# A change to a kernel

A Trainium2 kernel in raw Bass. Each change is traced through the code before it is run; then its result is given, and at the end why.

## The inputs

From the reference program:

~~~python
D_MODEL = 1024
BATCH = 1
SEQ = 128
DEPTH = 2
DEC_BATCH = 1
DEC_SEQ = 256
PAST_LEN = 128
GRID_W = 64
HA = 4
DHA = 64
A_W = HA * 2 * DHA
POOL_WINDOWS = (2, 4, 8, 16)
POOL_G = 4
POOL_GC = 128
POOL_W = POOL_G * POOL_GC
HC = 8
KVC = 2
REPC = HC // KVC
DHC = 64
WINDOW = 128
C_W = HC * DHC
N_BRANCH = 3
BRANCH_W = 512
QBLK = 128
SPLITS = (A_W, A_W, A_W, POOL_W, C_W, KVC * DHC, KVC * DHC)
IN_W = sum(SPLITS)
ROPE_BASE = 10000.0
ROT_HALF = 32
D_FF = 2816
N_EXP = 8
TOP_K = 2
D_FF_E = 1408
N_DENSE = (DEPTH + 1) // 2
N_MOE = DEPTH // 2
EPS = 1e-6
NEG_INF = -1e30
kernel_name = "hybrid_diffusion_prefix_step"
F32 = jnp.float32
_drawn_inputs = setup_inputs
def setup_inputs(seed: int = 0) -> dict:
    key = jax.random.key(seed)
    ks = iter(jax.random.split(key, 40))
    def nrm(shape, scale=1.0):
        return jax.random.normal(next(ks), shape, F32) * scale
    def gain(shape):
        return 1.0 + nrm(shape, 0.05)
    D = D_MODEL
    return {
        "x_prompt": nrm((BATCH, SEQ, D)),
        "x_sample": nrm((DEC_BATCH, DEC_SEQ, D)),
        "cache_diff_k": nrm((DEC_BATCH, DEPTH, PAST_LEN, HA, 2, DHA)),
        "cache_diff_v": nrm((DEC_BATCH, DEPTH, PAST_LEN, HA, 2 * DHA)),
        "cache_win_k": nrm((DEC_BATCH, DEPTH, PAST_LEN, KVC, DHC)),
        "cache_win_v": nrm((DEC_BATCH, DEPTH, PAST_LEN, KVC, DHC)),
        "c": nrm((DEC_BATCH, D)),
        "c_ctx": nrm((D,)),
        "w_ada": nrm((DEPTH, D, 6 * D), 0.5 * D ** -0.5),
        "b_ada": nrm((DEPTH, 6 * D), 0.01),
        "norm1_g": gain((DEPTH, D)),
        "norm2_g": gain((DEPTH, D)),
        "w_in": nrm((DEPTH, D, IN_W), D ** -0.5),
        "w_gate": nrm((DEPTH, D, N_BRANCH * D), D ** -0.5),
        "lam_p": nrm((DEPTH, 4, DHA), 0.1),
        "subln_g": gain((DEPTH, 2 * DHA)),
        "w_pool": nrm((DEPTH, POOL_G, POOL_GC, POOL_GC), POOL_GC ** -0.5),
        "pool_scale": gain((DEPTH, POOL_W)),
        "sink": nrm((DEPTH, HC), 0.5),
        "w_branch": nrm((DEPTH, N_BRANCH, BRANCH_W, D), BRANCH_W ** -0.5),
        "w_out": nrm((DEPTH, D, D), D ** -0.5),
        "w_ff_gate": nrm((N_DENSE, D, D_FF), D ** -0.5),
        "w_ff_up": nrm((N_DENSE, D, D_FF), D ** -0.5),
        "w_ff_down": nrm((N_DENSE, D_FF, D), D_FF ** -0.5),
        "w_router": nrm((N_MOE, D, N_EXP), D ** -0.5),
        "w_ex_gate": nrm((N_MOE, N_EXP, D, D_FF_E), D ** -0.5),
        "w_ex_up": nrm((N_MOE, N_EXP, D, D_FF_E), D ** -0.5),
        "w_ex_down": nrm((N_MOE, N_EXP, D_FF_E, D), D_FF_E ** -0.5),
        "final_g": gain((D,)),
    }
def setup_inputs(seed=0):
    import zlib
    import numpy as np
    out = dict(_drawn_inputs(seed))
    spreads = {}
    factors = {'cache_win_k': 3.122,
     'cache_win_v': 3.073,
     'b_ada': 2.898,
     'subln_g': 4.454,
     'pool_scale': 4.079,
     'sink': 22.681,
     'norm2_g': 2.674}
    for name, (base, spread) in spreads.items():
        noise = np.random.default_rng([zlib.crc32(name.encode()), seed]).standard_normal(out[name].shape)
        drawn = base * np.exp(spread * noise) if base else spread * noise
        out[name] = __import__('jax').numpy.asarray(drawn.astype(out[name].dtype))
    for name, factor in factors.items():
        out[name] = (out[name] * factor).astype(out[name].dtype)
    return out
~~~

## The kernel

This version passes the check below. Parts that the changes do not touch are left out, as marked.

~~~python
import math
from contextlib import ExitStack
import numpy as np
import concourse.bass as bass
from concourse import mybir
F32 = mybir.dt.float32
F32R = mybir.dt.float32r
ALU = mybir.AluOpType
ACT = mybir.ActivationFunctionType
X = mybir.AxisListType.X
P = 128
D = 1024
KD = D // P
DEPTH = 2
BLK = 3
T = BLK * P
GRID_W = 64
HA, DHA = 4, 64
HC, KVC, DHC = 8, 2, 64
# ... lines 20 to 29 left out
N_EXP = 8
N_HALF = D_FF // F_U
MAX_TASKS = N_EXP + (2 * T - 1) // (P + 1)
RING = 3
SLOT = 16 * P
# ... lines 35 to 40 left out
MRAW = 6
# ... lines 42 to 48 left out
N_ADA = 6 * D // P
ADA_SLOTS = (8, 4, 8, 7, 6, 6)
ADA_FROM = (0, 8, 12, 26, 36, 42, 20, 33)
GAP1, GAP2 = 6, 7
GAP_SLOTS = {GAP1: 6, GAP2: 3}
# ... lines 54 to 63 left out
SQS = (1, 2, 2 + N_HALF, 3 + N_HALF)
SQ0 = (0, 5, 5 + 5 * N_HALF, 10 + 5 * N_HALF)
# ... lines 66 to 72 left out
SH1, SC1, G1, SH2, SC2, G2 = (8 * i for i in range(6))
def shape_constants():
    ident = np.eye(P, dtype=np.float32)
# ... lines 76 to 101 left out
    before = (q[:, None] < q[None, :]).astype(np.float32)
# ... lines 103 to 109 left out
SLOT_COLS = 2 * P + BLK
def prefix_step_kernel(nc, a, outs, const):
    y_prompt, y_sample, new_dk, new_dv, new_wk, new_wv = outs
    ctx = ExitStack()
    with ctx:
        top = [(nc.sbuf_base + 31) // 32 * 32]
        sb_end = nc.sbuf_base + nc.sbuf_bytes_remaining
        def at(name, cols, offset, dt=F32, shape=None):
            return nc.alloc_sbuf_tensor_at(name, [P] + list(shape or [cols]), dt, offset=offset)
        def place(name, shape, dt=F32):
# ... lines 120 to 123 left out
        def sem(name):
            return ctx.enter_context(nc.semaphore(name))
# ... lines 126 to 129 left out
        xT_at = top[0]
        xT = place("xT", [KD, T])
        hhi_at = top[0]
        hhi = place("hhi", [KD, T], F32R)
        hlo_at = top[0]
        hlo = place("hlo", [KD, T], F32R)
        scratch_at = top[0]
        macc = place("macc", [KD, T])
        gbuf_at = top[0]
        gbuf = place("gbuf", [4, T])
        oraw_at = top[0]
        oraw = place("oraw", [4, T])
        ohi_at = top[0]
        ohi = place("ohi", [4, T], F32R)
        olo_at = top[0]
        olo = place("olo", [4, T], F32R)
        rcol = place("rcol", [2, BLK])
        cst = place("cst", [C_POOL])
        ones = place("ones", [P])
        epsc = place("epsc", [1])
        wpool = place("wpool", [4, P])
        wrout = place("wrout", [KD, 32])
# ... lines 152 to 157 left out
        mods = place("mods", [DEPTH, N_ADA, 2])
        amul = place("amul", [DEPTH, 2, KD, 2])
# ... lines 160 to 166 left out
        posx = place("posx", [BLK, N_EXP])
# ... lines 168 to 174 left out
        shared = top[0]
# ... lines 176 to 202 left out
        poolm = at("poolm", POOL_COLS, scratch_at, shape=[4, T + 2 * P])
        hidhi = at("hidhi", KF * T, shared, F32R, [KF, T])
        hidlo = at("hidlo", KF * T, shared + KF * T * 4, F32R, [KF, T])
        sil = at("sil", 2 * T, shared + 2 * KF * T * 4, shape=[2, T])
        val = at("val", 2 * T, shared + 2 * KF * T * 4 + 3072, shape=[2, T])
# ... lines 208 to 214 stand in the diff
        xgl = at("xgl", D, moe_at + 4 * D, F32R, [KD, P])
        xrow = at("xrow", D, moe_at + 8 * D)
        ymax = at("ymax", BLK * D, xT_at, shape=[BLK, D])
        ymin = at("ymin", BLK * D, scratch_at, shape=[BLK, D])
        esil = at("esil", 512, oraw_at)
        lrow = at("lrow", T, oraw_at)
# ... lines 221 to 226 stand in the diff
        owner = at("owner", NQ * N_EXP, gbuf_at + 1536, shape=[NQ, N_EXP])
        by_task = at("by_task", BLK * NQ * N_EXP, gbuf_at + 1536 + 4 * NQ * N_EXP, shape=[BLK, NQ, N_EXP])
        slotc_at = gbuf_at + 1536 + 4 * (BLK + 1) * NQ * N_EXP
        slotc = at("slotc", SLOT_COLS, slotc_at)
# ... lines 231 to 236 left out
        ssum = at("ssum", 2 * T, olo_at + 3072, shape=[2, T])
# ... lines 238 to 242 left out
        ident = cst[:, 0:P]
# ... lines 244 to 246 left out
        ps = ctx.enter_context(nc.psum_tensor("ps", [P, 8, 512], F32))
# ... lines 248 to 255 left out
        res_done, half_done, down_m = sem("res_done"), sem("half_done"), sem("down_m")
        rstd_ready, rms_bc = sem("rstd_ready"), sem("rms_bc")
# ... lines 258 to 260 left out
        sqs_done, mod_done = sem("sqs_done"), sem("mod_done")
        sq_done, ssq_done, xn_done, hf_done = sem("sq_done"), sem("ssq_done"), sem("xn_done"), sem("hf_done")
# ... lines 263 to 266 left out
        layer_in = [sem(f"layer_in{l}") for l in range(DEPTH)]
# ... lines 268 to 277 left out
        merge_top = sem("merge_top")
# ... lines 279 to 285 stand in the diff
        xr_in, xg_tr, xgh_done, xg_ready = sem("xr_in"), sem("xg_tr"), sem("xgh_done"), sem("xg_ready")
        token_part = sem("token_part")
        half_rows, half_high = sem("half_rows"), sem("half_high")
# ... lines 289 to 295 left out
        sil_done, hid_done, unit_done = sem("sil_done"), sem("hid_done"), sem("unit_done")
# ... lines 297 to 302 stand in the diff
        lam_done, lam_sums, chain_p = sem("lam_done"), sem("lam_sums"), sem("chain_p")
        rt_sub, rt_exp, wrout_in = sem("rt_sub"), sem("rt_exp"), sem("wrout_in")
# ... lines 305 to 361 left out
        def sum_bank(i):
            return 0 if i == 2 else 4
# ... lines 364 to 370 left out
        def _(sp):
# ... lines 372 to 487 left out
            last = sp.value_load(tasks[0:1, NQ:NQ + 1], min_val=N_EXP - 1, max_val=MAX_TASKS - 1)
# ... lines 489 to 503 left out
        def _(pool):
# ... lines 505 to 525 left out
            pool.dma_start(wrout[:, :, 0:N_EXP], a["w_router"][0].rearrange("(k p) e -> p k e", p=P)).then_inc(wrout_in, 16)
            pool.wait_ge(res_done, 8)
            for half in range(2):
                pool.dma_start(yd.rearrange("(t p) d -> p t d", p=P)[:, :, 512 * half:512 * half + 512],
                               cst[:, 0:512].unsqueeze(1).to_broadcast([P, MAX_TASKS, 512])).then_inc(yd_out, 16)
            pool.wait_ge(unit_done, 8 + 8 * N_HALF)
            pool.wait_ge(gap_done, sum(GAP_SLOTS.values()))
# ... lines 533 to 542 stand in the diff
                               ).then_inc(rows_in, 16)
            pool.dma_start(rows[:, 2, :], a["final_g"].rearrange("(o d) -> o d", o=1).to_broadcast([P, D])
                           ).then_inc(rows_in, 16)
            def gather(n, col):
                pool.indirect_dma_start(xrow[:, :], None, h2d, bass.IndirectOffsetOnAxis(ap=idxi[:, col:col + 1], axis=0)
                                        ).then_inc(xr_in, 16)
            def store(q):
# ... lines 550 to 555 stand in the diff
            last = pool.value_load(tasks[0:1, NQ:NQ + 1], min_val=N_EXP - 1, max_val=MAX_TASKS - 1)
            with pool.Fori(0, last) as q:
# ... lines 558 to 563 left out
            pool.wait_ge(yd_out, last * 16 + 32)
# ... lines 565 to 572 left out
        def _(pe):
# ... lines 574 to 579 left out
            def ada_product(phase, i):
                n, last, bank = ada_slot(phase, i), ADA_SLOTS[phase] - 1, 7
                if phase == 0:
                    bank, i, last = (7, 3)[i // 2 % 2], i % 2, 1
# ... lines 584 to 590 left out
            def gap_product(phase, i):
                last = GAP_SLOTS[phase] - 1
# ... lines 593 to 612 left out
            def mean_squares(i):
                parts = [ssum[:, 0, :], macc[:, 6, :], macc[:, 7, :]]
                if i == 2:
                    parts[1:1] = [ssum[:, 1, :], macc[:, 4, :], macc[:, 5, :]]
                for n, part in enumerate(parts):
                    left = len(parts) - n
                    if n == 0:
                        pe.wait_ge(sqs_done, SQS[i])
                    elif left <= 4:
                        pe.wait_ge(sq_done, SQ0[i] + (3 if left > 2 else 6 - left))
                    for b in range(BLK):
                        t = slice(b * P, (b + 1) * P)
                        mm = pe.matmul(ps[:, sum_bank(i) + b, 0:1], part[:, t], ones[:, 0:1], start=(n == 0), stop=(left == 1))
                mm.then_inc(ssq_done, 1)
# ... lines 627 to 634 stand in the diff
                                   stop=True)
                mm.then_inc(rms_bc, 1)
# ... lines 637 to 648 stand in the diff
                mm.then_inc(x2_tr, 1)
# ... lines 650 to 804 left out
            def head_squares(l):
                pe.wait_ge(osq_done, l + 1)
                for h in range(4):
                    g = slice(32 * h, 32 * h + 32)
                    mm = pe.matmul(ps[g, 4, 0:T], ones[:, 0:32], osq[:, h, :], start=True, stop=True,
                                   tile_position=(0, 32 * h))
# ... lines 811 to 882 left out
            def out_projection(l):
# ... lines 884 to 886 left out
                for half in range(2):
                    pe.wait_ge(merged_ready, 2 * l + half + 1)
                    for n in first:
# ... lines 890 to 892 left out
                        for j in range(2):
                            for k in range(4 * half, 4 * half + 4):
                                mm = mm3(ps[:, 2 * gate_pair(l, n) + j, 0:T], [y[:, k, j * P:(j + 1) * P] for y in w],
                                         [y[:, k, :] for y in (hhi, hlo)], k == 0, k == KD - 1)
                            if half:
                                mm.then_inc((half_done, mm_done)[j], 1)
                for j in range(2, 4):
                    n = out_slot(l, j)
# ... lines 901 to 932 stand in the diff
                for c in range(1, 4):
                    mm = pe.matmul(ps[:, 6, 0:32], ones[:, :], selz[:, 24 - 8 * c:56 - 8 * c], start=False, stop=(c == 3))
# ... lines 935 to 945 stand in the diff
            def slots_of(n):
                pe.wait_ge(gat_ready, n)
                pe.matmul(ps[:, 7, 0:1], gat[:, 0, :], ones[:, 0:1], start=True, stop=True).then_inc(idx_mm, 1)
# ... lines 949 to 1021 left out
            def experts():
                first_rows()
                pe.wait_ge(pos_ready, 1)
                last = pe.value_load(tasks[0:1, NQ:NQ + 1], min_val=N_EXP - 1, max_val=MAX_TASKS - 1)
# ... lines 1026 to 1112 left out
            for l in range(DEPTH):
# ... lines 1114 to 1118 left out
                branch(l, 1)
# ... lines 1120 to 1127 stand in the diff
                    experts()
        @block.scalar
        def _(act):
# ... lines 1131 to 1170 left out
            def square(m0, m1):
                act.activation(macc[:, m0:m1, :], xT[:, m0:m1, :], ACT.Square).then_inc(sq_done, 1)
            def root(i):
                act.wait_ge(ssq_done, i + 1)
                act.activation(rcol[:, 0, :], ps[:, sum_bank(i):sum_bank(i) + BLK, 0], ACT.Sqrt, scale=1.0 / D, bias=epsc[:, 0:1]).then_inc(rms_done, 1)
            def residual_turned(b):
                act.wait_ge(x2_tr, b + 1)
                act.activation(xtok2[:, b, :], ps[:, 2 * b:2 * b + 2, :].rearrange("p a c -> p (a c)"), copy).then_inc(x2_ev, 1)
            def modulate(i):
# ... lines 1180 to 1187 stand in the diff
                        if p == 2:
                            hi(win_slot(0, 1))
                        if p == 3:
                            act.activation(lamp[:, :, :], lamp[:, :, :], ACT.Exp).then_inc(v_ev, 1)
                            ada_group(3)
                        act.wait_ge(mods_ready, p + 1)
                    single = p == 0 and i in (1, 2)
                    if single:
                        act.wait_ge(mod_done, 4 * i + 1)
                        act.activation(hhi[:, 0, :], macc[:, 0, :], copy).then_inc(first_high, 1)
                    act.wait_ge(xn_done, 4 * i + p + 1)
                    k = 2 * p + single
                    for v, t in ((0, slice(P, T)), (1, slice(0, P))):
                        act.activation(macc[:, k, t], macc[:, k, t], ACT.Identity,
                                       scale=amul[:, l, which, k, v:v + 1],
# ... lines 1203 to 1211 stand in the diff
                    ada_end((GAP1, GAP2)[i - 1])
# ... lines 1213 to 1241 left out
            def turned_evac(l, ti):
# ... lines 1243 to 1245 left out
                if b1 > b0 + 1:
                    dst, scale = (qTA, DHA ** -0.5) if ti == 1 else (qTC, DHC ** -0.5)
# ... lines 1248 to 1278 left out
            def attention(l, kind):
                st0, it0, phase = 24 * l + 12 * kind, 24 * l + 12 * kind, 2 + 2 * l + kind
                def exps(t):
# ... lines 1282 to 1286 left out
                    for m in range(2):
                        x = act.activation(ebuf[:, p, m, k], ps[:, 2 * p + m, c], ACT.Exp,
                                           bias=small[:, p, m:m + 1], accum_out=small[:, p, 2 + m:3 + m])
# ... lines 1290 to 1364 left out
            def expert_hi(s, q):
                n0, m = UNITS_AT[1], s % E_UNIT
                turn = q * (E_UNIT // MRAW * 16) + 16 * (s // MRAW + 1)
                act.wait_ge(mraw_in[m % MRAW], turn)
                act.wait_ge(mm_done, q * E_UNIT + (n0 + s - RING + 1))
                act.activation(whi[:, m % RING, 0:E_USED[m]], mraw[m % MRAW][:, 0:E_USED[m]], copy).then_inc(hi_done, 1)
# ... lines 1371 to 1375 left out
            def expert_task(q, more):
                n0 = UNITS_AT[1]
                for s in range(E_UNIT):
# ... lines 1379 to 1384 left out
                        act.activation(esil[:, 0:CHUNKS[c]], ps[:, 2 * (c % 2), 0:CHUNKS[c]], ACT.Silu).then_inc(esil_done, 1)
# ... lines 1386 to 1391 stand in the diff
                        gathered(q + 2, q * E_UNIT + (n0 + E_GU))
                    if s == E_UNIT - 3 and not more:
                        act.wait_ge(choice_tr, 1)
                        act.activation(gat[:, :, :].rearrange("p b c -> p (b c)"), ps[:, 7, 0:T], copy).then_inc(choice_ready, 1)
# ... lines 1396 to 1405 left out
            def experts():
                act.activation(fin[:, 1, 0:1], epsc[:, :], copy).then_inc(ya_ev, 1)
# ... lines 1408 to 1418 stand in the diff
                    expert_task(q, True)
                expert_task(last, False)
                act.activation(fin[:, 1, 0:1], epsc[:, :], ACT.Sqrt)
                for b in range(BLK):
                    act.wait_ge(fin_x, b + 1)
                    act.activation(ysq[:, :], xtok2[:, b, :], ACT.Square, accum_out=fin[:, 0, b:b + 1]).then_inc(fin_sq, 1)
# ... lines 1425 to 1461 left out
            for l in range(DEPTH):
# ... lines 1463 to 1498 left out
                for half in range(2):
                    k = slice(4 * half, 4 * half + 4)
                    act.wait_ge(mm_done, gate_slot(l, 2, 1, 1) + 1)
                    act.wait_ge(merge_done, 6 * l + 5 + half)
                    act.activation(hhi[:, k, :], macc[:, k, :], copy, scale=0.5).then_inc(mh_done, 1)
# ... lines 1504 to 1509 stand in the diff
                    else:
                        hi(out_slot(l, j + 2))
                    if j:
                        act.wait_ge(res_done, 8 * l + 2 * j)
                        square(2 * j - 2, 2 * j)
                table(ACT.Sqrt)
# ... lines 1516 to 1535 stand in the diff
        def _(dve):
            count = [0]
            def link(ins):
                count[0] += 1
                ins.then_inc(chain_v, 1)
                dve.wait_ge(chain_v, count[0])
            def lo(n):
# ... lines 1543 to 1545 left out
                dve.tensor_tensor(wlo[:, n % RING, :], raw[:, n % RING, :], whi[:, n % RING, :].bitcast(F32),
                                  ALU.subtract).then_inc(lo_done, 1)
            def first_sum(base):
                dve.wait_ge(sq_done, base + 2)
                link(dve.tensor_tensor(ssum[:, :, :], macc[:, 0:2, :], macc[:, 2:4, :], ALU.add))
            def second_sum(base):
                dve.wait_ge(sq_done, base + 3)
                link(dve.tensor_tensor(ssum[:, :, :], ssum[:, :, :], macc[:, 4:6, :], ALU.add))
                dve.tensor_tensor(ssum[:, 0, :], ssum[:, 0, :], ssum[:, 1, :], ALU.add).then_inc(sqs_done, 1)
            def reciprocal_root(i):
                dve.wait_ge(rms_done, i + 1)
                dve.reciprocal(rcol[:, 1, :], rcol[:, 0, :]).then_inc(rstd_ready, 1)
            def scaled(i, p):
                dve.wait_ge(rms_bc, i + 1)
                ch = slice(2 * p, 2 * p + 2)
# ... lines 1561 to 1569 left out
            def first_channel(i):
# ... lines 1571 to 1576 left out
                x.then_inc(mod_done, 1)
                dve.tensor_tensor(macc[:, 1, :], xT[:, 1, :], ps[:, 6, 0:T], ALU.mult).then_inc(xn_done, 1)
                dve.wait_ge(first_high, i)
                dve.tensor_tensor(hlo[:, 0, :], macc[:, 0, :], hhi[:, 0, :].bitcast(F32), ALU.subtract).then_inc(first_ready, 1)
            def h_low(i, p):
                k = slice(2 * p + (p == 0 and i in (1, 2)), 2 * p + 2)
                dve.wait_ge(hf_done, 4 * i + p + 1)
                dve.tensor_tensor(hlo[:, k, :], macc[:, k, :], hhi[:, k, :].bitcast(F32), ALU.subtract).then_inc(h_ready, 1)
            def normalise(i):
                for p in range(4):
                    if p == 0 and i in (1, 2):
                        first_channel(i)
# ... lines 1589 to 1598 stand in the diff
                m = mods[:, l, c0:c1]
# ... lines 1600 to 1608 left out
            def first_modulations(g):
                dve.wait_ge(ada_read, g + 1)
                ch = slice(2 * g, 2 * g + 2)
# ... lines 1612 to 1748 left out
            def residual(l, n, j):
                for c in range(2):
# ... lines 1751 to 1755 left out
                    for v, t in ((0, slice(P, T)), (1, slice(0, P))):
# ... lines 1757 to 1767 stand in the diff
                gt, eq = (rcmp[:, i].rearrange("p b (e j) -> p b e j", e=8) for i in range(2))
                first_wins = tri.rearrange("p (e j) -> p e j", e=8).unsqueeze(1).to_broadcast(pairs)
                dve.tensor_tensor(gt, other, mine, ALU.is_gt)
                link(dve.tensor_tensor(eq, other, mine, ALU.is_equal))
# ... lines 1772 to 1775 left out
                link(dve.tensor_reduce(mx, lg, X, ALU.max))
                dve.tensor_tensor(lg, lg, mx.unsqueeze(2).to_broadcast([P, BLK, 8]), ALU.subtract).then_inc(rt_sub, 1)
# ... lines 1778 to 1785 stand in the diff
                link(dve.tensor_scalar(count, ps[:, 6, 24:32], 2 * P + 0.5, None, ALU.is_gt))
# ... lines 1787 to 1802 left out
                link(dve.tensor_tensor(base, slotc[:, P:P + NQ], base, ALU.subtract))
                link(dve.tensor_scalar(base, base, float(P), 1.0, ALU.mult, ALU.add))
# ... lines 1805 to 1810 stand in the diff
                link(x)
                link(dve.tensor_reduce(posq[:, :, :], by_task[:, :, :, :], X, ALU.add))
                link(dve.tensor_tensor(posq[:, :, :], posq[:, :, :], base.unsqueeze(1).to_broadcast([P, BLK, NQ]),
                                       ALU.subtract))
# ... lines 1815 to 1822 stand in the diff
                dve.wait_ge(rt_exp, 1)
# ... lines 1824 to 1854 left out
            def token_matrix(pos, q):
# ... lines 1856 to 1860 left out
                dve.tensor_tensor(gat[:, 0, :], gat[:, 0, :], gat[:, 1, :], ALU.add).then_inc(token_part, 1)
                dve.wait_ge(token_part, 2 * q + 2)
                dve.tensor_tensor(gat[:, 0, :], gat[:, 0, :], gat[:, 2, :], ALU.add).then_inc(gat_ready, 1)
# ... lines 1864 to 1866 left out
            def gathered_low(n):
# ... lines 1868 to 1878 stand in the diff
                dve.tensor_tensor(wlo[:, m % RING, 0:E_USED[m]], mraw[m % MRAW][:, 0:E_USED[m]],
                                  whi[:, m % RING, 0:E_USED[m]].bitcast(F32), ALU.subtract).then_inc(lo_done, 1)
            def expert_task(q, more):
# ... lines 1882 to 1921 left out
                dve.tensor_copy(ysb[:, 512:D], ps[:, 5, :]).then_inc(yv_ev, 1)
            def experts():
                dve.wait_ge(pos_ready, 1)
                last = dve.value_load(tasks[0:1, NQ:NQ + 1], min_val=N_EXP - 1, max_val=MAX_TASKS - 1)
# ... lines 1926 to 1935 left out
                def scaled(b):
                    dve.wait_ge(fin_std, b + 1)
# ... lines 1938 to 1944 stand in the diff
                    from_rows(b)
# ... lines 1946 to 1948 left out
            def units():
                n0 = UNITS_AT[0]
                for u in range(N_HALF):
                    def unit_lo(s):
                        used = len(DOWN[s - GU]) * D if GU <= s < UNIT else SLOT
                        dve.wait_ge(hi_done, u * UNIT + split_count(n0 + s + 1))
                        dve.tensor_tensor(wlo[:, s % RING, 0:used], raw[:, s % RING, 0:used],
                                          whi[:, s % RING, 0:used].bitcast(F32), ALU.subtract).then_inc(lo_done, 1)
# ... lines 1957 to 1994 left out
            for l in range(DEPTH):
# ... lines 1996 to 2029 left out
                for j in range(4):
# ... lines 2031 to 2034 left out
                    if j == 2:
                        first_sum(SQ0[2 * l + 1])
# ... lines 2037 to 2045 stand in the diff
                    units()
# ... lines 2047 to 2071 left out
~~~

## The check

Each version is built for the chip and then run in the instruction-level simulator with its race detector on. The run must end, and the outputs must be finite and agree with the reference within bounds. A version can fail by a data race, a semaphore race, a deadlock, NaN or inf, wrong values, a read of memory that it has not written, or a refusal by the build. The simulator fills memory that was never written with NaN and refuses most reads of bytes that still belong to an earlier tile.

## Change 1, to the kernel above

~~~diff
--- before.py
+++ after.py
@@ -208,7 +208,14 @@
         mraw = [raw[:, j, :] for j in range(RING)] + [
             at(f"mraw{j}", SLOT, shared + 4 * SLOT * j)[:, :] for j in range(MRAW - RING)]
         rows = at("rows", 3 * D, shared + 4 * SLOT * (MRAW - RING), shape=[3, D])
-        h2tok = at("h2tok", BLK * D, hhi_at, shape=[BLK, D])
+        h2tok = at("h2tok", BLK * D, xT_at, shape=[BLK, D])
+        shrow = at("shrow", 2 * D, ohi_at, shape=[2, D])
+        modrow = at("modrow", 512, oraw_at)
+        over_at = shared + 4 * SLOT * (MRAW - RING) + 12 * D
+        murow = at("murow", 2 * D, over_at, shape=[2, D])
+        wr2 = at("wr2", 2 * KD * 32, over_at + 8 * D, shape=[2, KD, 32])
+        assert over_at + 8 * D + 8 * KD * 32 <= top[0] and ohi_at + 8 * D <= olo_at + 3072
+        hmod = at("hmod", D, scratch_at, shape=[KD, P])
         xtok2 = at("xtok2", BLK * D, hlo_at, shape=[BLK, D])
         moe_at = hhi_at
         xgh = at("xgh", D, moe_at, F32R, [KD, P])
@@ -221,6 +228,10 @@
         ysq = at("ysq", D, oraw_at + 5632)
         evalu = at("evalu", 512, oraw_at + 2048)
         gat = at("gat", T, oraw_at + 4096, shape=[BLK, P])
+        slot1 = at("slot1", P, oraw_at + 2048)
+        prompt = at("prompt", P, oraw_at + 2560)
+        shlog = at("shlog", 2 * N_EXP, oraw_at + 3072, shape=[2, N_EXP])
+        shdiff = at("shdiff", KD, oraw_at + 3200)
         ehh = at("ehh", KF * P, oraw_at + 5632, F32R, [KF, P])
         ehl = at("ehl", KF * P, oraw_at + 5632 + 4 * KF * P, F32R, [KF, P])
         NQ = MAX_TASKS + 2
@@ -279,7 +290,8 @@
         mh_done, merged_ready = sem("mh_done"), sem("merged_ready")
         rt_done, sel_ready = sem("rt_done"), sem("sel_ready")
         mraw_in = [sem(f"mraw_in{j}") for j in range(MRAW)]
-        h2_tr, h2_ev, h2_out, slotc_in, pos_mm = sem("h2_tr"), sem("h2_ev"), sem("h2_out"), sem("slotc_in"), sem("pos_mm")
+        h2_rows, h2_out, slotc_in, pos_mm = sem("h2_rows"), sem("h2_out"), sem("slotc_in"), sem("pos_mm")
+        wr2_ready, sh_mm, half_mod, h_mod = sem("wr2_ready"), sem("sh_mm"), sem("half_mod"), sem("h_mod")
         x2_tr, x2_ev, g2_tr, g2_ready = sem("x2_tr"), sem("x2_ev"), sem("g2_tr"), sem("g2_ready")
         g2_out, rows_in, rt_rows, lrow_ready = sem("g2_out"), sem("rows_in"), sem("rt_rows"), sem("lrow_ready")
         pos_ready, gat_ready, idx_mm, idx_ready = sem("pos_ready"), sem("gat_ready"), sem("idx_mm"), sem("idx_ready")
@@ -297,6 +309,7 @@
         y_out = sem("y_out")
         h2d = nc.dram_tensor("h2d", [T, D], F32).ap()
         g2d = nc.dram_tensor("g2d", [KD, 2 * P], F32).ap()
+        m2d = nc.dram_tensor("m2d", [KD, 4 * P], F32).ap()
         yd = nc.dram_tensor("yd", [MAX_TASKS * P, D], F32).ap()
         chain_v, chain_u, chain_m = sem("chain_v"), sem("chain_u"), sem("chain_m")
         rms_done, orms_done = sem("rms_done"), sem("orms_done")
@@ -533,10 +546,15 @@
             layer_loads(1)
             pool.wait_ge(merge_done, 6 * DEPTH)
             pool.dma_start(slotc[:, :], const[:, C_SLOT:C_SLOT + SLOT_COLS]).then_inc(slotc_in, 16)
-            pool.wait_ge(g2_ready, 1)
+            pool.wait_ge(g2_ready, 2)
+            pool.dma_start(m2d, modrow[0:KD, :]).then_inc(g2_out, 16)
             pool.dma_start(g2d, adarow[0:KD, :]).then_inc(g2_out, 16)
             pool.wait_ge(o_ready, 3 * DEPTH)
-            pool.wait_ge(g2_out, 16)
+            pool.wait_ge(g2_out, 32)
+            for i in (2, 3, 0, 1):
+                pool.dma_start((shrow if i < 2 else murow)[:, i % 2, :].rearrange("p (k c) -> p k c", k=KD),
+                               m2d.rearrange("(o k) (i c) -> i o k c", o=1, i=4)[i].to_broadcast([P, KD, P])
+                               ).then_inc(rows_in, 16)
             for v in range(2):
                 pool.dma_start(rows[:, v, :].rearrange("p (k c) -> p k c", k=KD),
                                g2d.rearrange("(o k) (v c) -> v o k c", o=1, v=2)[v].to_broadcast([P, KD, P])
@@ -550,6 +568,19 @@
                 pool.wait_ge(ya_ev, q + 2)
                 pool.wait_ge(yv_ev, q + 2)
                 pool.dma_start(yd[bass.ds(q * P, P), :], ysb[:, :]).then_inc(yd_out, 16)
+            pool.wait_ge(rows_in, 16 * 7)
+            pool.wait_ge(rstd_ready, 2 * DEPTH)
+            pool.wait_ge(x2_tr, BLK)
+            for b in range(BLK):
+                v = int(b == 0)
+                pool.wait_ge(x2_ev, b + 1)
+                pool.tensor_scalar(h2tok[:, b, :], xtok2[:, b, :], rcol[:, 1, b:b + 1], None, ALU.mult).then_inc(h2_rows, 1)
+                pool.wait_ge(h2_rows, 3 * b + 1)
+                pool.tensor_tensor(h2tok[:, b, :], h2tok[:, b, :], murow[:, v, :], ALU.mult).then_inc(h2_rows, 1)
+                pool.wait_ge(h2_rows, 3 * b + 2)
+                pool.tensor_tensor(h2tok[:, b, :], h2tok[:, b, :], shrow[:, v, :], ALU.add).then_inc(h2_rows, 1)
+            pool.wait_ge(h2_rows, 3 * BLK)
+            pool.dma_start(h2d.rearrange("(b p) d -> p b d", p=P), h2tok[:, :, :]).then_inc(h2_out, 16)
             pool.wait_ge(h2_out, 16)
             pool.wait_ge(yd_out, 32)
             pool.wait_ge(pos_ready, 1)
@@ -627,8 +658,6 @@
                 gap = {1: GAP1, 2: GAP2}.get(i)
                 if gap:
                     gap_product(gap, 0)
-                if i == 3:
-                    residual_turned(0)
                 pe.wait_ge(rstd_ready, i + 1)
                 for b in range(BLK):
                     mm = pe.matmul(ps[:, 6, b * P:(b + 1) * P], rcol[:, 1, b:b + 1].to_broadcast([P, P]), ident, start=True,
@@ -637,12 +666,7 @@
                 if gap:
                     for n in range(1, GAP_SLOTS[gap]):
                         gap_product(gap, n)
-                if i == 3:
-                    for b in (1, 2):
-                        residual_turned(b)
             def residual_turned(b):
-                if b == 0:
-                    pe.wait_ge(res_done, 16)
                 for k in range(KD):
                     mm = pe.transpose(ps[:, 2 * b + k // 4, (k % 4) * P:(k % 4 + 1) * P],
                                       xT[:, k, b * P:(b + 1) * P], ident)
@@ -901,32 +925,57 @@
                     if l == 1 and j == 2:
                         pe.wait_ge(merge_done, 6 * DEPTH)
                         for v in range(2):
+                            pe.transpose(ps[0:KD, 6, v * P:(v + 1) * P], mods[:, 1, SH2:SH2 + KD, v], ident)
+                            pe.transpose(ps[0:KD, 6, (2 + v) * P:(3 + v) * P], amul[:, 1, 1, :, v], ident)
                             mm = pe.transpose(ps[0:KD, 7, v * P:(v + 1) * P], mods[:, 1, G2:G2 + KD, v], ident)
                         mm.then_inc(g2_tr, 1)
+                        pe.wait_ge(wrout_in, 16)
+                        for v in range(2):
+                            for k in range(KD):
+                                mm = pe.matmul(ps[:, 5, v * N_EXP:(v + 1) * N_EXP],
+                                               mods[:, 1, SH2 + k, v:v + 1].to_broadcast([P, P]), wrout[:, k, 0:N_EXP],
+                                               start=(k == 0), stop=(k == KD - 1))
+                        mm.then_inc(sh_mm, 1)
                     pe.wait_ge(lo_done, split_count(n + 1))
                     pe.wait_ge(res_done, 8 * l + 2 * (j - 1))
                     wide(l, n, slot(n, KD), (hhi, hlo))
             def router():
-                pe.wait_ge(wrout_in, 16)
-                for k in range(KD):
-                    if k % 2 == 0:
-                        pe.wait_ge(chain_m, 8 * 3 + k + 2)
-                        pe.wait_ge(mod_done, 4 * 3 + k // 2 + 1)
+                def raw_logits(k):
                     g = 32 * (k % 4)
-                    mm = pe.matmul(ps[g:g + 32, 7, 0:T], wrout[:, k, :], macc[:, k, :], start=(k < 4), stop=(k >= 4),
-                                   tile_position=(0, g))
-                mm.then_inc(rt_rows, 1)
+                    for v, t in ((0, slice(P, T)), (1, slice(0, P))):
+                        mm = pe.matmul(ps[g:g + 32, 7, t], wr2[:, v, k, :], xT[:, k, t], start=(k < 4 and v == 0),
+                                       stop=(k >= 4 and v == 1),
+                                       tile_position=(0, g))
+                    return mm
+                def squares_part(n, last):
+                    for b in range(BLK):
+                        part = (ssum[:, 0, :], macc[:, 6, :], macc[:, 7, :])[n]
+                        mm = pe.matmul(ps[:, sum_bank(3) + b, 0:1], part[:, b * P:(b + 1) * P], ones[:, 0:1], start=(n == 0),
+                                       stop=last)
+                    return mm
+                pe.wait_ge(wr2_ready, 1)
+                pe.wait_ge(g2_ready, 2)
+                pe.wait_ge(res_done, 14)
+                for k in range(6):
+                    raw_logits(k)
+                pe.wait_ge(wr2_ready, 2)
+                pe.wait_ge(sqs_done, SQS[3])
+                squares_part(0, False)
+                raw_logits(6)
+                pe.wait_ge(sq_done, SQ0[3] + 4)
+                squares_part(1, False)
+                pe.wait_ge(res_done, 16)
+                raw_logits(7).then_inc(rt_rows, 1)
+                pe.wait_ge(sq_done, SQ0[3] + 5)
+                squares_part(2, True).then_inc(ssq_done, 1)
                 pe.wait_ge(lrow_ready, 1)
                 for b in range(BLK):
                     mm = pe.matmul(ps[:, 7, T + b * N_EXP:T + (b + 1) * N_EXP], lrow[:, b * P:(b + 1) * P], pick[:, 0:N_EXP],
                                    start=True, stop=True)
                 mm.then_inc(rt_done, 1)
+                pe.wait_ge(rstd_ready, 2 * DEPTH)
                 for b in range(BLK):
-                    pe.wait_ge(x2_ev, b + 1)
-                    for k in range(KD):
-                        mm = pe.transpose(ps[:, 2 * b + k // 4, (k % 4) * P:(k % 4 + 1) * P],
-                                          macc[:, k, b * P:(b + 1) * P], ident)
-                    mm.then_inc(h2_tr, 1)
+                    residual_turned(b)
                 pe.wait_ge(sel_ready, 1)
                 pe.wait_ge(slotc_in, 16)
                 pe.matmul(ps[:, 6, 0:32], slotc[:, 0:P], selz[:, 24:56], start=True, stop=False)
@@ -935,11 +984,12 @@
                 mm.then_inc(pos_mm, 1)
             def first_rows():
                 pe.wait_ge(gat_ready, 1)
-                pe.wait_ge(h2_ev, BLK)
+                pe.wait_ge(x2_ev, BLK)
+                pe.matmul(ps[:, 4, 0:P], ones[:, :], prompt[:, :], start=True, stop=True)
                 for k in range(KD):
                     for b in range(BLK):
-                        mm = pe.matmul(ps[:, 2 + k // 4, (k % 4) * P:(k % 4 + 1) * P], h2tok[:, b, k * P:(k + 1) * P],
-                                       gat[:, b, :], start=(b == 0), stop=(b == BLK - 1))
+                        mm = pe.matmul(ps[:, (2 if b else 0) + k // 4, (k % 4) * P:(k % 4 + 1) * P],
+                                       xtok2[:, b, k * P:(k + 1) * P], gat[:, b, :], start=(b < 2), stop=(b != 1))
                     if k == 3:
                         mm.then_inc(half_rows, 1)
                 mm.then_inc(xg_tr, 1)
@@ -1120,8 +1170,8 @@
                 attention(l, 1)
                 branch(l, 2)
                 out_projection(l)
-                mean_squares(2 * l + 1)
                 if l == 0:
+                    mean_squares(1)
                     units()
                 else:
                     router()
@@ -1180,8 +1230,6 @@
                 l, which = i // 2, i % 2
                 sh = (SH1, SH2)[which]
                 for p in range(4):
-                    if i == 3 and p < 2:
-                        residual_turned(p)
                     if i == 0:
                         if p == 1:
                             ada_group(2)
@@ -1203,9 +1251,8 @@
                                        bias=mods[:, l, sh + k, v:v + 1]).then_inc(chain_m, 1)
                     act.wait_ge(chain_m, 8 * i + 2 * p + 2)
                     act.wait_ge(mod_done, 4 * i + p + 1)
-                    if i < 3:
-                        ch = slice(k, 2 * p + 2)
-                        act.activation(hhi[:, ch, :], macc[:, ch, :], copy).then_inc(hf_done, 1)
+                    ch = slice(k, 2 * p + 2)
+                    act.activation(hhi[:, ch, :], macc[:, ch, :], copy).then_inc(hf_done, 1)
                     if i in (1, 2) and p == 1:
                         ada_rows((GAP1, GAP2)[i - 1])
                 if i in (1, 2):
@@ -1386,6 +1433,7 @@
                     if s in (6, 10, 14):
                         c = (s - 6) // 4
                         act.wait_ge(ht_done, q * 3 + (c + 1))
+                        act.wait_ge(h2_out, 16)
                         act.activation(ehh[:, 4 * c:4 * c + CHUNKS[c] // P, :].rearrange("p k c -> p (k c)"),
                                        ps[:, 6 + c % 2, 0:CHUNKS[c]], copy).then_inc(ehh_done, 1)
                     if s == 13 and more:
@@ -1408,11 +1456,14 @@
                 act.wait_ge(rt_sub, 1)
                 act.activation(rsm[:, :, 8:16], rsm[:, :, 8:16], ACT.Exp).then_inc(rt_exp, 1)
                 expert_hi(2, 0)
-                act.wait_ge(h2_out, 16)
                 for h in range(2):
                     act.wait_ge((half_rows, xg_tr)[h], 1)
-                    act.activation(xgh[:, 4 * h:4 * h + 4, :].rearrange("p k c -> p (k c)"), ps[:, 2 + h, :], copy
-                                   ).then_inc(half_high, 1)
+                    for k in range(4 * h, 4 * h + 4):
+                        act.activation(hmod[:, k, :], ps[:, 2 + h, (k % 4) * P:(k % 4 + 1) * P], ACT.Identity,
+                                       scale=amul[:, 1, 1, k, 0:1], bias=mods[:, 1, SH2 + k, 0:1]).then_inc(half_mod, 1)
+                for h in range(2):
+                    act.wait_ge(h_mod, h + 1)
+                    act.activation(xgh[:, 4 * h:4 * h + 4, :], hmod[:, 4 * h:4 * h + 4, :], copy).then_inc(half_high, 1)
                 act.wait_ge(pos_ready, 1)
                 last = act.value_load(tasks[0:1, NQ:NQ + 1], min_val=N_EXP - 1, max_val=MAX_TASKS - 1)
                 with act.Fori(0, last) as q:
@@ -1504,6 +1555,7 @@
                 for j in range(4):
                     if l == 1 and j == 2:
                         act.wait_ge(g2_tr, 1)
+                        act.activation(modrow[0:KD, :], ps[0:KD, 6, :], copy).then_inc(g2_ready, 1)
                         act.activation(adarow[0:KD, :], ps[0:KD, 7, 0:2 * P], copy).then_inc(g2_ready, 1)
                     if l == 1 and j >= 2:
                         expert_hi(j - 2, 0)
@@ -1516,20 +1568,17 @@
                 for m in (6, 7):
                     act.wait_ge(res_done, 8 * l + m + 1)
                     square(m, m + 1)
-                root(2 * l + 1)
-                modulate(2 * l + 1)
                 if l == 0:
+                    root(1)
+                    modulate(1)
                     units()
                 else:
-                    residual_turned(2)
                     act.wait_ge(rt_rows, 1)
+                    act.wait_ge(g2_out, 32)
                     act.activation(lrow[:, :], ps[:, 7, 0:T], copy).then_inc(lrow_ready, 1)
+                    root(3)
                     for b in range(BLK):
-                        act.wait_ge(h2_tr, b + 1)
-                        act.activation(h2tok[:, b, :], ps[:, 2 * b:2 * b + 2, :].rearrange("p a c -> p (a c)"), copy
-                                       ).then_inc(h2_ev, 1)
-                    act.wait_ge(h2_ev, BLK)
-                    act.dma_start(h2d.rearrange("(b p) d -> p b d", p=P), h2tok[:, :, :]).then_inc(h2_out, 16)
+                        residual_turned(b)
                     experts()
             act.wait_ge(kv_out, 16 * 4 * DEPTH)
         @block.vector
@@ -1589,10 +1638,9 @@
                         continue
                     scaled(i, p)
                     shifted(i, p)
-                    if i < 3 and p:
+                    if p:
                         h_low(i, p - 1)
-                if i < 3:
-                    h_low(i, 3)
+                h_low(i, 3)
             def modulations(l, c0, c1, norms, read):
                 dve.wait_ge(ada_read, read)
                 b = cols[:, l, R_BADA + c0:R_BADA + c1].unsqueeze(2).to_broadcast([P, c1 - c0, 2])
@@ -1757,11 +1805,25 @@
                         x = dve.scalar_tensor_tensor(xT[:, m, t], ps[:, 2 * gate_pair(l, n) + c, t], mods[:, l, G1 + m, v:v + 1],
                                                      xT[:, m, t], ALU.mult, ALU.add)
                     x.then_inc(res_done, 1)
+            def router_weights():
+                dve.wait_ge(wrout_in, 16)
+                for v in range(2):
+                    x = dve.tensor_tensor(wr2[:, v], wrout[:, :, :], amul[:, 1, 1, :, v:v + 1].to_broadcast([P, KD, 32]), ALU.mult)
+                x.then_inc(wr2_ready, 1)
+                dve.wait_ge(slotc_in, 16)
+                dve.tensor_scalar(slot1[:, :], slotc[:, P:2 * P], 1.0, None, ALU.add)
+                link(dve.tensor_tensor(shdiff[:, :], mods[:, 1, SH2:SH2 + KD, 1], mods[:, 1, SH2:SH2 + KD, 0], ALU.subtract))
             def router():
+                reciprocal_root(3)
+                dve.wait_ge(rstd_ready, 2 * DEPTH)
+                dve.wait_ge(wr2_ready, 2)
                 dve.wait_ge(rt_done, 1)
                 lg, ex = rsm[:, :, 8:16], rsm[:, :, 8:16]
                 sel = selz[:, 24:48].rearrange("p (b e) -> p b e", b=BLK)
-                link(dve.tensor_copy(lg, ps[:, 7, T:T + BLK * 8].rearrange("p (b e) -> p b e", b=BLK)))
+                for b in range(BLK):
+                    x = dve.scalar_tensor_tensor(lg[:, b, :], ps[:, 7, T + b * N_EXP:T + (b + 1) * N_EXP], rcol[:, 1, b:b + 1],
+                                                 shlog[:, int(b == 0), :], ALU.mult, ALU.add)
+                link(x)
                 mx = small[:, 0, 0:BLK]
                 pairs = [P, BLK, 8, 8]
                 mine, other = lg.unsqueeze(3).to_broadcast(pairs), lg.unsqueeze(2).to_broadcast(pairs)
@@ -1778,8 +1840,9 @@
                 dve.wait_ge(pos_mm, 1)
                 pos = ps[:, 6, 0:BLK * 8].rearrange("p (b e) -> p b e", b=BLK)
                 link(dve.scalar_tensor_tensor(posx[:, :, :], pos, 1.0, sel, ALU.add, ALU.mult))
+                dve.tensor_scalar(prompt[:, :], slot1[:, :], posx[:, 0, 0:1], None, ALU.is_equal)
                 for b in range(BLK):
-                    x = dve.tensor_scalar(gat[:, b, :], slotc[:, P:2 * P], 1.0, posx[:, b, 0:1], ALU.add, ALU.is_equal)
+                    x = dve.tensor_scalar(gat[:, b, :], slot1[:, :], posx[:, b, 0:1], rcol[:, 1, b:b + 1], ALU.is_equal, ALU.mult)
                 x.then_inc(gat_ready, 1)
                 count, first, behind = tk[:, 0, 0:8], tk[:, 1, 0:8], tk[:, 2, 0:8]
                 link(dve.tensor_scalar(tk[:, 3, 0:8], ps[:, 6, 24:32], P + 0.5, None, ALU.is_gt))
@@ -1805,6 +1868,7 @@
                 link(dve.tensor_scalar(tk[:, 3, 0:1], tk[:, 2, 7:8], -1.0, None, ALU.add))
                 dve.tensor_copy(tasks[:, 0:NQ], tk[:, 5, :])
                 dve.tensor_copy(tasks[:, NQ:NQ + 1], tk[:, 3, 0:1]).then_inc(pos_ready, 1)
+                first_modulated(0)
                 for b in range(BLK):
                     x = dve.tensor_tensor(by_task[:, b], owner[:, :, :], posx[:, b, :].unsqueeze(1).to_broadcast([P, NQ, 8]),
                                           ALU.mult)
@@ -1815,8 +1879,9 @@
                 dve.memset(fin[:, 0, 0:1], 0.0).then_inc(val_done, 3)
                 dve.memset(fin[:, 0, 1:2], 0.0).then_inc(ehid_done, 3)
                 dve.memset(fin[:, 0, 2:3], 0.0).then_inc(yv_ev, 1)
-                for h in range(2):
-                    first_low(h)
+                first_low(0)
+                first_modulated(1)
+                first_low(1)
             def shares():
                 ex, mx = rsm[:, :, 8:16], small[:, 0, 0:BLK]
                 sel = selz[:, 24:48].rearrange("p (b e) -> p b e", b=BLK)
@@ -1868,11 +1933,20 @@
                 dve.wait_ge(xgh_done, n - 1)
                 dve.tensor_tensor(xgl[:, :, :].rearrange("p k c -> p (k c)"), ps[:, 2:4, :].rearrange("p a c -> p (a c)"),
                                   xgh[:, :, :].rearrange("p k c -> p (k c)").bitcast(F32), ALU.subtract).then_inc(xg_ready, 2)
+            def first_modulated(h):
+                dve.wait_ge(half_mod, 4 * h + 4)
+                ks = range(4 * h, 4 * h + 4)
+                for k in ks:
+                    x = dve.scalar_tensor_tensor(hmod[:, k, :], ps[:, h, (k % 4) * P:(k % 4 + 1) * P], amul[:, 1, 1, k, 1:2],
+                                                 hmod[:, k, :], ALU.mult, ALU.add)
+                link(x)
+                for k in ks:
+                    x = dve.scalar_tensor_tensor(hmod[:, k, :], ps[:, 4, 0:P], shdiff[:, k:k + 1], hmod[:, k, :], ALU.mult, ALU.add)
+                x.then_inc(h_mod, 1)
             def first_low(h):
                 dve.wait_ge(half_high, h + 1)
                 k = slice(4 * h, 4 * h + 4)
-                dve.tensor_tensor(xgl[:, k, :].rearrange("p k c -> p (k c)"), ps[:, 2 + h, :],
-                                  xgh[:, k, :].rearrange("p k c -> p (k c)").bitcast(F32), ALU.subtract).then_inc(xg_ready, 1)
+                dve.tensor_tensor(xgl[:, k, :], hmod[:, k, :], xgh[:, k, :].bitcast(F32), ALU.subtract).then_inc(xg_ready, 1)
             def expert_lo(s, q):
                 m = s % E_UNIT
                 dve.wait_ge(hi_done, q * E_UNIT + split_count(UNITS_AT[1] + s + 1))
@@ -1938,7 +2012,7 @@
                     link(dve.reciprocal(fin[:, 1, b:b + 1], fin[:, 1, b:b + 1]))
                     dve.scalar_tensor_tensor(xtok2[:, b, :], xtok2[:, b, :], fin[:, 1, b:b + 1], rows[:, 2, :],
                                              ALU.mult, ALU.mult).then_inc(fin_y, 1)
-                dve.wait_ge(rows_in, 48)
+                dve.wait_ge(rows_in, 16 * 7)
                 dve.wait_ge(others_sum, 3)
                 link(gated(0, ymax[:, 0, :]))
                 for b in range(BLK):
@@ -2037,9 +2111,15 @@
                     if j == 3:
                         second_sum(SQ0[2 * l + 1])
                     residual(l, out_slot(l, j), j)
-                reciprocal_root(2 * l + 1)
-                normalise(2 * l + 1)
+                    if l == 1 and j == 1:
+                        router_weights()
+                    if l == 1 and j == 2:
+                        dve.wait_ge(sh_mm, 1)
+                        dve.tensor_copy(shlog[:, :, :], ps[:, 5, 0:2 * N_EXP].rearrange("p (v e) -> p v e", v=2)
+                                        ).then_inc(wr2_ready, 1)
                 if l == 0:
+                    reciprocal_root(1)
+                    normalise(1)
                     modulations(0, 5 * KD, N_ADA, (), ada_turn(GAP1))
                     modulations(1, 0, 2 * KD, (0,), ada_turn(GAP1))
                 if l == 0:
~~~

### Trace

1. Hunks in order.
   - Buffers: `h2tok` moves to `xT_at`. `shrow`, `modrow`, `murow`, `wr2`, `hmod`, `slot1`, `prompt`, `shlog` and `shdiff` are new.
   - Semaphores and DRAM: `h2_rows`, `wr2_ready`, `sh_mm`, `half_mod`, `h_mod` and `m2d` are new; `h2_tr` and `h2_ev` go.
   - Pool: extra DMAs on `g2_out` (32) and `rows_in` (112). It now computes `h2tok` and stores `h2d`.
   - PE: transposes into bank 6, shift logits into bank 5, raw logits from `xT` into bank 7, squares in banks 4 to 6, first rows in banks 0 to 3, prompt mask in bank 4.
   - ACT: `modrow` copy, `lrow`, `root(3)`, `hmod`, `xgh`; `h2_out` wait moved to `ehh`.
   - DVE: `router_weights`, `shlog`, scaled logits, `first_modulated`; norm 3 removed.

2. Space. `over_at` = shared + 4·2048·3 + 12288 = shared + 36864. `murow` ends at +45056 and `wr2` at +47104, guarded by the assert. `shrow` is 8192 bytes, so it covers `ohi` (6144) and 2048 bytes of `olo`. `ssum` starts at `olo_at + 3072`, so the sums survive. In `oraw`, `slot1` 2048..2560, `prompt` 2560..3072, `shlog` 3072..3136 and `shdiff` 3200..3232 are disjoint; `gat` begins at 4096.

3. Can the `shrow` DMA overwrite `ohi` under the last branch? Pool has passed `merge_done, 6 * DEPTH`, so all six merges of layer 1 have consumed the branch matmuls. Most of what lived in `shared` under `wr2` and `murow` is in omitted lines; DVE writes `wr2` after residual j=1, also after every merge. Whether a cache store still reads there is not printed.

4. Bank 6 gets four 128-column transposes and bank 7 two. `g2_tr` sits on the last, and ACT copies both with `g2_ready` 1 and 2. PE reuses bank 7 after `g2_ready, 2`. Bank 5 is read by DVE into `shlog`, raising `wr2_ready` to 2, and `squares_part(0, False)` is behind that value. The pairs of `gate_pair` are omitted; the old sums already used banks 4 to 6 before residual j=3.

5. DRAM and row order: the columns of `m2d` are shift v=0, shift v=1, gain v=0, gain v=1. The loop (2,3,0,1) sends 2,3 to `murow` and 0,1 to `shrow`. Both stores complete at `g2_out` 32 before the reads. `rows_in` counts 4 + 2 + 1 = 7 DMAs, 112, matching both printed waits. `lrow` overlays `modrow`, and ACT waits for `g2_out, 32` first.

6. Raw logits, strip g=0: k=0, v=0 starts on columns 128..383 and clears that bank and quadrant. v=1 without start hits clear bits at 0..127 and overwrites, as the Trainium skill's PSUM page gives. k=4 accumulates on both ranges. The stop flag is only on v=1, and that page gives `last_mm` no effect. k=0..5 need `res_done` 14 = 8 + 6; k=7 has 16. All strips are done when `rt_rows` fires.

7. Squares: ACT raises `sq_done` three times for pairs, then for channels 6 and 7. The waits +4 and +5 match `macc[:, 6]` and `macc[:, 7]`. Cycle? PE issues the last square before waiting on `lrow_ready`; ACT writes `lrow` on `rt_rows`, then `root(3)` waits for `ssq_done` 4; DVE's reciprocal follows, giving `rstd_ready` 4, then PE turns the residual. No cycle. Banks 4 and 5 are rewritten only after that reciprocal, so the root read is over.

8. Removed norm 3: its `chain_m`, `mod_done`, `xn_done` and `hf_done` increments had their printed layer-1 consumer in the old router, also removed. The removed `res_done, 16` wait in `residual_turned` is replaced by the one before `raw_logits(7)`.

9. Logit value: raw product with gain-scaled weights, times rstd, plus the shift's logits. Block 0 picks v=1 in `shlog[:, int(b == 0), :]`, matching the prompt slice. `sh_mm` sums eight k with start at k=0 for each v; the second start clears bits of a finished group. The DVE operation has one PSUM tensor input.

10. `h2tok` over `xT`: Pool waits for `x2_tr, BLK`. By the TensorE page matmuls complete in order, so raw logits and transposes have read `xT`. `rstd_ready` 4 places the squares before it. `h2_rows` runs 1,2,3 then 4,5,6 then 7,8,9; waits 3b+1, 3b+2 and 9 agree. The partitions stay with the same core.

11. First rows: for each k, b=0 goes to bank 0 or 1 as a complete group; b=1 starts and b=2 ends in bank 2 or 3. `gat` carries rstd. `hmod` = gain0·sample + shift0, then + gain1·prompt, then + mask·(shift1 − shift0), right for both kinds. Empty slots receive shift0 rather than zero, finite and owned by no token.

12. `hmod` order: `half_mod` reaches 4 and 8; `link(x)` separates DVE's in-place passes; ACT copies after `h_mod` 1 and 2; DVE's low part waits for `half_high`. ACT fills both halves before waiting for `h_mod`, DVE needs only 4 first, so nothing locks. ACT reads banks 2 and 3 while DVE reads 0, 1 and 4: no shared bank.

13. Can expert 0 write bank 1 while `first_modulated(1)` reads it? `first_low(0)` raises `xg_ready` to 1 before that read. The gate product uses bank 0 at c=0, already read by then. Up probably uses bank 1. If a slot ran up for k 0..3 on `xg_ready` 1, this would be a race; if the gate's k 4..7 comes first, `xg_ready` 2 closes it. The PE lines are left out, so no fault is established.

14. `xgh` no longer needs `h2_out`, because `h2tok` has left `hhi_at`. `ehh` spans `oraw_at` + 5632..11264 over `shrow`; the new `act.wait_ge(h2_out, 16)` before it covers Pool's reads. `ehl` comes from `ehh`. `xtok2` stays until the final stage, which needs Pool's later stores. `prompt` and `slot1` under `evalu` are consumed before expert values exist.

15. Weighing: the printed counts, arithmetic and reuse agree. The riskiest new access is DVE's bank 1 read in `first_modulated(1)`, closed if PE's first bank 1 write needs `xg_ready` 2; the unprinted occupants of `shared` come second. The riskiest printed reuse, `shrow` under `ehh`, is closed by the moved `h2_out` wait. No printed line shows a failure, so a pass is expected.

Verdict before the run: it passes the check (chance of passing: 70 in 100).

### Result

The version failed with a data race.

~~~text
RaceCondition: Single-core race (core 0)
READ(xT_53) without proper synchronization with prior op WRITE(xT_53) which is DVE instruction #706, but this READ is only synchronized with DVE instructions through #705.
Prior Instruction I-10995 : DVE TensorScalarPtr wait:S[half_done]>=8 out=[dt.float32@xT_53_set+2432:[[3072, 128], [1, 256]]] in=[dt.float32@ps_set+1152:[[4096, 128], [1, 256]], dt.float32@mods_73_set+140:[[192, 128], [1, 1]], dt.float32@xT_53_set+2432:[[3072, 128], [1, 256]]] op0=AluOpType.mult reverse0=False op1=AluOpType.add reverse1=False apply_transpose=False is_tensor_scalar_addr=False is_scalar_tensor_tensor=True is_tensor_tensor_scan=False negate_second_output=False 
Current Instruction I-7379 :  PE Matmult out=[dt.float32@ps_set+265856:[[4096, 32], [1, 256]]] in=[dt.float32@xT_53_set+2432:[[3072, 128], [1, 256]], dt.float32@wr2_133_set+192:[[512, 128], [1, 32]]] start_tensor_calc=False stop_tensor_calc=False tile_size=(128, 32) tile_position=(0, 64) 
Prior Instruction Traceback:
  File
~~~

## Trying a fix

Both instructions touch `xT` at element 2432 = 6·384 + 128, channel 6, columns 128 to 383. The write is DVE's #706, the residual of j=3, c=0; the read is PE's `raw_logits(6)`: weight offset 192 = 6·32 and tile position 64 = 32·(6 % 4) agree. That residual raises `res_done` to 8 + 7 = 15. The change's router has waited only for `res_done` 14, channels 0 to 5, and for `sqs_done`, raised by `second_sum` before this residual. The waits for `sq_done` +4 and `res_done` 16 come afterwards. The traceback is cut. A repair must put count 15 before `raw_logits(6)`; raising the first wait would hold back channels 0 to 5 too. Channel 7 has 16, and the squares have their own counts.

~~~diff
--- before.py
+++ after.py
@@ -962,4 +962,5 @@
                 pe.wait_ge(sqs_done, SQS[3])
                 squares_part(0, False)
+                pe.wait_ge(res_done, 15)
                 raw_logits(6)
                 pe.wait_ge(sq_done, SQ0[3] + 4)
~~~

Count 15 comes with the last write of channel 6, so both reads of `raw_logits(6)` follow it. No deadlock arises: the residual needs only matmuls that PE issued in `out_projection`, and the sixteenth increment is ordered by DVE after the fifteen counted. Everything behind this line has not been reached yet. The omitted order of expert 0's writes to bank 1 against `first_modulated(1)`, and the occupants of `shared`, remain the main risks; the printed counts favour a pass. Chance of passing: 72 in 100.

The patched version passed the check.

The pass confirms that count 15 closes the reported race and that nothing the check tests lay behind it; the patched version was not run on a chip. The patch cures the fault, and gives up only the overlap of `raw_logits(6)` with its residual. The cause's "has waited only for" is inexact: `wr2_ready` 1 and 2 and `g2_ready` 2 were waited for too, none covering channel 6. Moving `raw_logits(6)` below the `+4` wait is another place.

## Why change 1 failed

The rule is that of the Trainium skill's architecture page: engines run in parallel and only semaphores order them. Before the change the router read `macc`, behind `chain_m` and `mod_done`, and PE's transposes of `xT` stood behind `res_done, 16`. On a chip PE could read channel 6 before its residual update and give wrong logits (not run).

The trace in hindsight. Step 6 went wrong: "k=0..5 need `res_done` 14 = 8 + 6; k=7 has 16." It checked the loop's last trip and the final channel and left out k=6, the one call between them. Step 7 then matched `+4` and `+5` to the square reads without noting that `raw_logits(6)` stands before the `+4` wait. Step 8's statement that the removed `res_done, 16` is replaced holds for the transposes, but the new wait stands after `raw_logits(6)`. The first sentence of step 8 is false, without bearing on the fault: the old router waited for `chain_m` and `mod_done` only, `xn_done` was consumed by ACT's `modulate`, and norm 3 raised no `hf_done`, because of `if i < 3`.

The printed code was enough: the call's own index names the channel, and DVE's loop shows `second_sum` before the last residual.

Step 15's "The printed counts, arithmetic and reuse agree" and "No printed line shows a failure" were thus false. Its riskiest candidate, the bank 1 read of step 13, is not the reported fault. The patched version keeps those lines and passed the check.

To carry over. When a consumer is moved onto a buffer updated channel by channel, write for each read index the semaphore value its last write gives, and compare it with the waits already passed. A wait on a sum that its engine issues before that update does not cover it.
